# Two-layer mixer: attention with pooling, then gated long convolution and Fourier mixing

A Trainium2 kernel in Tile, and a series of changes to it. Each change is traced through the code, then its result is given.

The kernel projects normalised, modulated activations with TensorE, using high and low F32R halves and three matmuls per product in `mm3`. The first layer computes attention scores in PSUM, takes a maximum and an exponential per row, transposes the probabilities through `pt` tiles and multiplies them with the values. The generator `filters` builds the long-convolution filters: matmuls into `acc`, a decay multiply into `ht`, DFT matmuls into `fa`, then the 16-point butterflies of `fft16` on `X`, which a DMA stores to `specd`. The second layer convolves in that transformed domain and mixes a second branch with DFT tables. Tile pools give tiles of one tag a fixed set of slots, and tracked reads and writes supply the semaphores between engines and DMAs.

## The inputs

The reference program's inputs, by name, type and shape:

~~~text
x: float32 [1, 2048, 1024]
c: float32 [1, 1024]
ctx: float32 [1, 256, 1024]
c_ctx: float32 [1024]
w_mod: float32 [2, 1024, 3072]
b_mod: float32 [2, 3072]
norm_g: float32 [2, 1024]
ev_w_in: float32 [1, 1024, 2560]
ev_w_out: float32 [1, 1024, 1024]
pool_w: float32 [1, 4, 64, 64]
pool_scale: float32 [1, 256]
q_norm_g: float32 [1, 128]
k_norm_g: float32 [1, 128]
od_w_in: float32 [1, 1024, 3584]
od_w_out: float32 [1, 1024, 1024]
hy_conv_w: float32 [1, 3, 2304]
hy_conv_b: float32 [1, 2304]
hy_w1: float32 [1, 33, 64]
hy_b1: float32 [1, 64]
hy_w2: float32 [1, 64, 64]
hy_b2: float32 [1, 64]
hy_w3: float32 [1, 64, 3072]
hy_freq: float32 [1, 64]
hy_skip: float32 [1, 2, 768]
fn_w: float32 [1, 256, 256]
final_g: float32 [1024]
~~~

## The kernel

This version passes the check below. Parts that the changes do not touch are left out, as marked.

~~~python
import math
from contextlib import ExitStack
import numpy as np
import concourse.bass as bass
import concourse.tile as tile
from concourse import mybir
from concourse._compat import with_exitstack
from concourse.masks import make_identity
F32 = mybir.dt.float32
F32R = mybir.dt.float32r
AF = mybir.ActivationFunctionType
ALU = mybir.AluOpType
AX = mybir.AxisListType
PSUM = bass.MemoryType.PSUM
DRAM = bass.MemoryType.DRAM
P = 128
D = 1024
KD = D // P
L = 2048
CTX = 256
NB = L // 512
EPS = 1e-6
HD = 128
NH = 6
NKV = 2
NKEY = CTX + L
KT = NKEY // P
SCALE = HD ** -0.5
EV_IN = 2560
OD_IN = 3584
HW_ = 768
NCH = HW_ // P
N2 = 16
WINDOWS = (2, 4, 8, 16)
PK1 = {"c": 0, "c_ctx": 8, "b0": 16, "b1": 40, "g0": 64, "g1": 72, "ps": 80}
PK2 = {"cw": 0, "cb": 54, "skip": 72}
TAN = math.tan(math.pi / 8)
C1 = math.cos(math.pi / 8)
RH = math.sqrt(0.5)
def constants():
# ... lines 41 to 55 left out
    dre, dim = np.cos(ang), -np.sin(ang)
    out["dft"] = np.stack([dre, dim], 2)
    g = np.stack([dre, dim], 2).transpose(3, 1, 2, 0) * (2.0 / 4096)
    out["idft"] = g
    tl = np.linspace(0.0, 1.0, L, dtype=np.float32)
    w = (np.float32(2.0 * math.pi) * np.arange(L, dtype=np.float32) / np.float32(L)).astype(np.float32)
    f = np.linspace(1e-4, 15, 16, dtype=np.float32)
    fw = (f[None, :] * w[:, None]).astype(np.float32).astype(f64)
    emb = np.concatenate([tl[:, None].astype(f64), np.cos(fw), -np.sin(fw)], 1)
    out["emb"] = emb[tp].T
    dl = np.linspace(math.log(1e-2) / 1.5, math.log(1e-2) / 0.3, HW_, dtype=np.float32)
    dec = np.exp(-(tl[:, None].astype(f64) * np.abs(dl)[None, :].astype(f64)))
    dec = dec.reshape(128, 16, NCH, P).transpose(2, 0, 1, 3)
    sel = [[2 * q + 1, (2 * q + 2) % 16, 15 - 2 * q, 14 - 2 * q] for q in range(8)]
    out["decay"] = np.stack([dec[:, :, q, :] for q in sel], 1)
    d = np.arange(256, dtype=f64)
    ang = 2 * np.pi * ((d[:, None] * d[None, :]) % 256) / 256
    s = 1.0 / math.sqrt(L * 256)
    out["dftd"] = np.stack([np.cos(ang) * s, np.sin(ang) * s], 0)
    tt = (16.0 * np.arange(64)[None, :] + np.arange(16)[:, None]).reshape(-1)
    ang = 2 * np.pi * ((tt[:, None] * tt[None, :]) % L) / L
    out["dftl"] = np.stack([np.cos(ang), np.sin(ang)], 1)
    alt = 1.0 - 2.0 * (tt % 2)
    out["alt"] = alt
    edge = np.ones((2, P, 16))
    for gi, win in enumerate(WINDOWS):
        for j in range(8):
            lo, hi = max(j - win // 2, 0), min(j + win // 2, L)
# ... lines 84 to 88 left out
    iw = np.ones((P, 2))
    for gi, win in enumerate(WINDOWS):
        iw[(gi % 2) * 64 : (gi % 2) * 64 + 64, gi // 2] = 1.0 / win
    out["invw"] = iw
    return {k: np.ascontiguousarray(v.astype(np.float32)) for k, v in out.items()}
def sbc(ap, n):
    return ap.unsqueeze(1).to_broadcast([ap.shape[0], n, ap.shape[1]])
def lbc(ap, n):
    return ap.unsqueeze(2).to_broadcast([ap.shape[0], ap.shape[1], n])
def fft16(v, X, T, inv):
    R, I = (1, 0) if inv else (0, 1)
    X5 = X.rearrange("p r (o i) c -> p r o i c", o=4)
    T5 = T.rearrange("p r (o i) c -> p r o i c", o=4)
    def xr(r, j):
        return X5[:, r, :, j, :] if inv else X5[:, r, j, :, :]
    def xr2(r, j0):
        if inv:
            return X5[:, r, :, j0 : j0 + 2, :].rearrange("p o i c -> p i o c")
        return X5[:, r, j0 : j0 + 2, :, :]
    tt = v.tensor_tensor
    stt = v.scalar_tensor_tensor
    for r in (0, 1):
        tt(out=T5[:, r, 0:2], in0=xr2(r, 0), in1=xr2(r, 2), op=ALU.add)
        tt(out=T5[:, r, 2:4], in0=xr2(r, 0), in1=xr2(r, 2), op=ALU.subtract)
    for r in (0, 1):
        tt(out=xr(r, 0), in0=T5[:, r, 0], in1=T5[:, r, 1], op=ALU.add)
        tt(out=xr(r, 2), in0=T5[:, r, 0], in1=T5[:, r, 1], op=ALU.subtract)
    tt(out=xr(R, 1), in0=T5[:, R, 2], in1=T5[:, I, 3], op=ALU.add)
    tt(out=xr(I, 1), in0=T5[:, I, 2], in1=T5[:, R, 3], op=ALU.subtract)
    tt(out=xr(R, 3), in0=T5[:, R, 2], in1=T5[:, I, 3], op=ALU.subtract)
    tt(out=xr(I, 3), in0=T5[:, I, 2], in1=T5[:, R, 3], op=ALU.add)
    for sl in (slice(6, 10, 3),):
        tt(out=T[:, R, sl], in0=X[:, R, sl], in1=X[:, I, sl], op=ALU.add)
        tt(out=T[:, I, sl], in0=X[:, I, sl], in1=X[:, R, sl], op=ALU.subtract)
    for sl in (slice(11, 15, 3),):
        tt(out=T[:, R, sl], in0=X[:, I, sl], in1=X[:, R, sl], op=ALU.subtract)
        stt(out=T[:, I, sl], in0=X[:, R, sl], scalar=-1.0, in1=X[:, I, sl], op0=ALU.mult, op1=ALU.subtract)
    stt(out=T[:, R, 5], in0=X[:, I, 5], scalar=TAN, in1=X[:, R, 5], op0=ALU.mult, op1=ALU.add)
    stt(out=T[:, I, 5], in0=X[:, R, 5], scalar=-TAN, in1=X[:, I, 5], op0=ALU.mult, op1=ALU.add)
    sl = slice(7, 14, 6)
    stt(out=T[:, R, sl], in0=X[:, R, sl], scalar=TAN, in1=X[:, I, sl], op0=ALU.mult, op1=ALU.add)
    stt(out=T[:, I, sl], in0=X[:, I, sl], scalar=TAN, in1=X[:, R, sl], op0=ALU.mult, op1=ALU.subtract)
    stt(out=T[:, R, 15], in0=X[:, I, 15], scalar=-TAN, in1=X[:, R, 15], op0=ALU.mult, op1=ALU.subtract)
    stt(out=T[:, I, 15], in0=X[:, R, 15], scalar=TAN, in1=X[:, I, 15], op0=ALU.mult, op1=ALU.subtract)
    def at(A5, r, b, k):
        return A5[:, r, b, k, :] if inv else A5[:, r, k, b, :]
    def at13(A5, r, b):
        return A5[:, r, b, 1:4:2, :] if inv else A5[:, r, 1:4:2, b, :]
    for r in (0, 1):
        for b in (0, 1):
            tt(out=at(T5, r, 2 + b, 0), in0=at(X5, r, b, 0), in1=at(X5, r, 2 + b, 0), op=ALU.add)
            tt(out=at(T5, r, b, 0), in0=at(X5, r, b, 0), in1=at(X5, r, 2 + b, 0), op=ALU.subtract)
    tt(out=at(T5, R, 2, 2), in0=at(X5, R, 0, 2), in1=at(X5, I, 2, 2), op=ALU.add)
    tt(out=at(T5, I, 2, 2), in0=at(X5, I, 0, 2), in1=at(X5, R, 2, 2), op=ALU.subtract)
    tt(out=at(T5, R, 0, 2), in0=at(X5, R, 0, 2), in1=at(X5, I, 2, 2), op=ALU.subtract)
    tt(out=at(T5, I, 0, 2), in0=at(X5, I, 0, 2), in1=at(X5, R, 2, 2), op=ALU.add)
    for r in (0, 1):
        tt(out=at(X5, r, 1, 2), in0=at(T5, r, 1, 2), in1=at(T5, r, 3, 2), op=ALU.add)
        tt(out=at(T5, r, 1, 2), in0=at(T5, r, 1, 2), in1=at(T5, r, 3, 2), op=ALU.subtract)
    for r in (0, 1):
        stt(out=at13(T5, r, 0), in0=at13(T5, r, 2), scalar=-RH, in1=at13(X5, r, 0), op0=ALU.mult, op1=ALU.add)
        stt(out=at13(T5, r, 2), in0=at13(T5, r, 2), scalar=RH, in1=at13(X5, r, 0), op0=ALU.mult, op1=ALU.add)
        tt(out=at13(X5, r, 1), in0=at13(T5, r, 1), in1=at13(T5, r, 3), op=ALU.add)
        tt(out=at13(T5, r, 1), in0=at13(T5, r, 1), in1=at13(T5, r, 3), op=ALU.subtract)
    for r in (0, 1):
        tt(out=at(X5, r, 0, 0), in0=at(T5, r, 2, 0), in1=at(T5, r, 3, 0), op=ALU.add)
        tt(out=at(X5, r, 2, 0), in0=at(T5, r, 2, 0), in1=at(T5, r, 3, 0), op=ALU.subtract)
    tt(out=at(X5, R, 1, 0), in0=at(T5, R, 0, 0), in1=at(T5, I, 1, 0), op=ALU.add)
    tt(out=at(X5, I, 1, 0), in0=at(T5, I, 0, 0), in1=at(T5, R, 1, 0), op=ALU.subtract)
    tt(out=at(X5, R, 3, 0), in0=at(T5, R, 0, 0), in1=at(T5, I, 1, 0), op=ALU.subtract)
    tt(out=at(X5, I, 3, 0), in0=at(T5, I, 0, 0), in1=at(T5, R, 1, 0), op=ALU.add)
    for pick, beta in ((lambda A, r, b: at(A, r, b, 2), RH), (at13, C1)):
        for r in (0, 1):
            stt(out=pick(X5, r, 0), in0=pick(X5, r, 1), scalar=beta, in1=pick(T5, r, 2), op0=ALU.mult, op1=ALU.add)
            stt(out=pick(X5, r, 2), in0=pick(X5, r, 1), scalar=-beta, in1=pick(T5, r, 2), op0=ALU.mult, op1=ALU.add)
        stt(out=pick(X5, R, 1), in0=pick(T5, I, 1), scalar=beta, in1=pick(T5, R, 0), op0=ALU.mult, op1=ALU.add)
        stt(out=pick(X5, I, 1), in0=pick(T5, R, 1), scalar=-beta, in1=pick(T5, I, 0), op0=ALU.mult, op1=ALU.add)
        stt(out=pick(X5, R, 3), in0=pick(T5, I, 1), scalar=-beta, in1=pick(T5, R, 0), op0=ALU.mult, op1=ALU.add)
        stt(out=pick(X5, I, 3), in0=pick(T5, R, 1), scalar=beta, in1=pick(T5, I, 0), op0=ALU.mult, op1=ALU.add)
@with_exitstack
def tile_net(ctx, tc, i, k, out, keep=None):
    nc = tc.nc
    v, s, g, pe, sy = nc.vector, nc.scalar, nc.gpsimd, nc.tensor, nc.sync
    keep = {} if keep is None else keep
    def pool(stack, name, bufs=1, space=None):
        kw = {} if space is None else {"space": space}
        return stack.enter_context(tc.tile_pool(name=name, bufs=bufs, **kw))
    def mv(dst, src):
        sy.dma_start(dst.bitcast(F32) if dst.dtype == F32R else dst, src.bitcast(F32) if src.dtype == F32R else src)
    dr = pool(ctx, "dr", 1, DRAM)
    def dram(name, shape, dt=F32):
        t = dr.tile(list(shape), dt, name=name)
        keep[name] = t
        return t
    qT = [[dram(f"qT{h}{x}", (P, L)) for x in "hl"] for h in range(NH)]
    kTd = [[dram(f"kT{h}{x}", (P, NKEY)) for x in "hl"] for h in range(NKV)]
    vd = [dram(f"v{x}", (NKEY, NKV * HD)) for x in "hl"]
    sg0 = [dram(f"sg0_{m}", (P, L)) for m in range(8)]
    av = [dram(f"av{m}", (P, L)) for m in range(2)]
    y0T = [[dram(f"y0T{m}{x}", (P, L)) for x in "hl"] for m in range(8)]
    x1d = dram("x1", (L, D))
    h1T = [[[dram(f"h1T{b}_{m}{x}", (P, 512)) for x in "hl"] for m in range(KD)] for b in range(NB)]
    ud = [dram(f"u{m}", (P, L)) for m in range(18)]
    sg1 = [dram(f"sg1_{m}", (P, L)) for m in range(8)]
    fid = [dram(f"fi{m}", (P, L)) for m in range(2)]
    y1T = [[dram(f"y1T{m}{x}", (P, L)) for x in "hl"] for m in range(8)]
    specd = [[dram(f"spec{j}_{o}", (P, 2, N2, P)) for o in range(2)] for j in range(NCH)]
    hdd = dram("hdd", (8, 64, 4, P))
    cp = pool(ctx, "cp")
    ident = cp.tile([P, P], F32, name="ident")
    make_identity(nc, ident)
    ones = cp.tile([P, P], F32, name="ones")
    g.memset(ones, 1.0)
    col1 = cp.tile([P, P], F32, name="col1")
    col2 = cp.tile([P, P], F32, name="col2")
    mod = [cp.tile([P, 24], F32, name=f"mod{n}") for n in range(2)]
    modc = cp.tile([P, 16], F32, name="modc")
    gsc = [cp.tile([P, KD], F32, name=f"gsc{n}") for n in range(3)]
    sc_n = cp.tile([P, 12], F32, name="sc_n")
    def split_to(src, hi, lo, hi_eng, lo_eng):
        if hi_eng is s:
            s.copy(hi, src)
        else:
            hi_eng.tensor_copy(hi, src)
        lo_eng.tensor_sub(lo, src, hi.bitcast(F32))
    def mm3(acc, ah, al, bh, bl, first, last):
        pe.matmul(acc, ah, bh, start=first, stop=False)
        pe.matmul(acc, ah, bl, start=False, stop=False)
        pe.matmul(acc, al, bh, start=False, stop=last)
    with ExitStack() as st:
# ... lines 219 to 224 left out
        )):
            pk = sp.tile([P, P], F32, tag="pk", name=f"pk{n}")
# ... lines 227 to 236 left out
            pt = pp.tile([P, P], F32, tag="pt", name=f"pt{n}")
            pe.transpose(pt, pk, ident)
            v.tensor_copy(dst, pt)
        cond = cp.tile([P, KD, 2], F32, name="cond")
        s.activation(cond.rearrange("p k n -> p n k"), col1[:, 0:16].rearrange("p (n k) -> p n k", n=2), AF.Silu)
        for n in range(2):
            acc = pp.tile([P, 24, 2], F32, tag="macc", name=f"macc{n}")
            for blk in range(6):
                wm = sp.tile([P, KD, 512], F32, tag="wm", name=f"wm{n}_{blk}")
# ... lines 246 to 258 left out
    def gate_rows(sp, pp, n):
        gb = sp.tile([P, D], F32, tag="gate", name=f"gate{n}", bufs=1)
        for j in range(KD):
            dg = sp.tile([P, P], F32, tag="dg", name=f"dg{n}_{j}")
            v.tensor_scalar(out=dg, in0=ident, scalar1=mod[n][:, 16 + j : 17 + j], scalar2=None, op0=ALU.mult)
            pb = pp.tile([P, 512], F32, tag="tp", name=f"pb{n}_{j}")
            pe.matmul(pb[:, :P], ones, dg, start=True, stop=True)
            s.copy(gb[:, j * P : (j + 1) * P], pb[:, :P])
        return gb
    def rstd_of(sp, ss, n, tag, scale):
        var = sp.tile([P, n], F32, tag=tag + "va", name=tag + "va")
        v.tensor_scalar(out=var, in0=ss, scalar1=scale, scalar2=EPS, op0=ALU.mult, op1=ALU.add)
        sd = sp.tile([P, n], F32, tag=tag + "sd", name=tag + "sd")
        s.activation(sd, var, AF.Sqrt)
        r = sp.tile([P, n], F32, tag=tag + "r", name=tag + "r")
        v.reciprocal(r, sd)
        v.tensor_mul(sd, r, r)
        v.tensor_mul(sd, sd, var)
        v.tensor_scalar(out=sd, in0=sd, scalar1=-0.5, scalar2=1.5, op0=ALU.mult, op1=ALU.add)
        v.tensor_mul(r, r, sd)
        return r
    def normed(sp, xt, nt):
        ss = sp.tile([P, nt], F32, tag="ss", name="ss")
        for t in range(nt):
            jk = sp.tile([P, D], F32, tag="jk", name="jk", bufs=1)
            s.activation(jk, xt[:, t, :], AF.Square, accum_out=ss[:, t : t + 1])
        r = rstd_of(sp, ss, nt, "n", 1.0 / D)
        for t in range(nt):
            v.tensor_scalar(out=xt[:, t, :], in0=xt[:, t, :], scalar1=r[:, t : t + 1], scalar2=None, op0=ALU.mult)
    def modulated(sp, pp, xt, nt, gs, sh, emit):
        w = nt * P
        for m in range(KD):
            pt = pp.tile([P, 512], F32, tag="tp", name="tp")
            for t in range(nt):
                pe.transpose(pt[:, t * P : (t + 1) * P], xt[:, t, m * P : (m + 1) * P], ident)
            hf = sp.tile([P, 512], F32, tag="hf", name="hf")
            s.activation(hf[:, :w], pt[:, :w], AF.Identity, bias=sh[:, m : m + 1], scale=gs[:, m : m + 1])
            hi, lo = emit(m)
            split_to(hf[:, :w], hi[:, :w], lo[:, :w], v, v)
    with ExitStack() as s2:
# ... lines 299 to 301 left out
        w1 = hc_.tile([33, 64], F32, name="hw1")
        w2 = hc_.tile([64, 64], F32, name="hw2")
        sy.dma_start(w1, i["hy_w1"][0])
        sy.dma_start(w2, i["hy_w2"][0])
        fr = hc_.tile([64, 3], F32, name="fr")
        for n, name in enumerate(("hy_freq", "hy_b1", "hy_b2")):
            sy.dma_start(fr[:, n : n + 1], i[name][0].rearrange("(p o) -> p o", o=1))
        fb = hc_.tile([64, 2], F32, name="fb")
        v.tensor_scalar(out=fb, in0=fr[:, 1:3], scalar1=fr[:, 0:1], scalar2=None, op0=ALU.mult)
        def sine(dst, acc, n):
            a = sp.tile([64, 512], F32, tag="sa", name="sa")
            s.activation(a, acc[:64, :], AF.Identity, bias=fb[:, n : n + 1], scale=fr[:, 0:1])
            q = sp.tile([64, 512], F32, tag="sq", name="sq_")
            v.tensor_scalar(out=q, in0=a, scalar1=1.0 / (2 * math.pi), scalar2=12582912.0, op0=ALU.mult, op1=ALU.add)
            v.tensor_scalar(out=q, in0=q, scalar1=-12582912.0, scalar2=None, op0=ALU.add)
            p1 = 6.28125
            p2 = float(np.float32(np.round((2 * math.pi - p1) * 2 ** 20) / 2 ** 20))
            p3 = 2 * math.pi - p1 - p2
            for pc in (p1, p2, p3):
                v.scalar_tensor_tensor(out=a, in0=q, scalar=-pc, in1=a, op0=ALU.mult, op1=ALU.add)
            v.tensor_scalar(out=a, in0=a, scalar1=3.1415925, scalar2=-3.1415925, op0=ALU.min, op1=ALU.max)
            s.activation(dst, a, AF.Sin)
        emb = hc_.tile([33, L], F32, name="emb")
        sy.dma_start(emb, k["emb"])
        hd1 = hc_.tile([64, L], F32, name="hd1")
        hd2 = hc_.tile([64, L], F32, name="hd2")
        for src, w, dst, n in ((emb, w1, hd1, 0), (hd1, w2, hd2, 1)):
            for b in range(NB):
                bl = slice(b * 512, (b + 1) * 512)
                acc = pm.tile([P, 512], F32, tag="h", name="facc")
                pe.matmul(acc[:64, :], w, src[:, bl], start=True, stop=True)
                sine(dst[:, bl], acc, n)
        h4 = hd2.rearrange("p (a b) -> p a b", a=N2)
        for q in range(8):
            for x, n in enumerate((2 * q + 1, (2 * q + 2) % N2, 15 - 2 * q, 14 - 2 * q)):
                sy.dma_start(hdd[q, :, x, :], h4[:, n, :])
    def filters(st, psum, tag):
        fc = pool(st, "f_c2", 1)
        sp = pool(st, "f_u", 1)
        dft = fc.tile([P, N2, 2, P], F32, name="fdft")
        sy.dma_start(dft, k["dft"])
        yield
        for j in range(NCH):
            jl = slice(j * P, j * P + P)
            skr = sp.tile([1, 2, P], F32, tag="skr", name="skr")
            sy.dma_start(skr, i["hy_skip"][:, :, jl])
            for o in range(2):
                w3 = sp.tile([64, 2, P], F32, tag="w3", name="w3", bufs=2)
                sy.dma_start(w3, i["hy_w3"][0].rearrange("p (x c) -> p x c", x=4)[:, 2 * o : 2 * o + 2, jl])
                rd = sp.tile([P, 2, P], F32, tag="rd", name="rd")
                X = sp.tile([P, 2, N2, P], F32, tag="X", name="fX")
                for grp in range(8):
                    a0, a1 = 2 * grp + 1, (2 * grp + 2) % N2
                    da = slice(a0, a0 + 2) if a1 else slice(15, None, -15)
                    dec = sp.tile([P, 4, P], F32, tag="dec", name="dec", bufs=2)
                    sy.dma_start(dec, k["decay"][j, grp])
                    ht = sp.tile([P, 4, P], F32, tag="ht", name="ht", bufs=2)
                    hd = sp.tile([64, 4, P], F32, tag="hd", name="hd", bufs=2)
                    sy.dma_start(hd, hdd[grp])
                    acc = psum.tile([P, 4, P], F32, tag=tag, name="hacc")
                    for q, n in enumerate((a0, a1, N2 - a0, (N2 - a1) % N2)):
                        pe.matmul(acc[:, q, :], hd[:, q, :], w3[:, q // 2, :], start=True, stop=True)
                    v.tensor_mul(ht, acc, dec)
                    v.tensor_reduce(out=rd[:, min(grp, 1), :], in_=ht.rearrange("p a b -> p b a"), axis=AX.X, op=ALU.add,
                                    apply_absolute_value=True)
                    if grp:
                        v.tensor_add(rd[:, 0, :], rd[:, 0, :], rd[:, 1, :])
                    yield
                    if a1 == 0:
                        sm = psum.tile([P, 512], F32, tag=tag, name="smacc")
                        pe.matmul(sm[:, 0:1], rd[:, 0, :], ones[:, 0:1], start=True, stop=True)
                        pe.matmul(sm[0:1, P : 2 * P], ones[:, 0:1], rd[:, 0, :], start=True, stop=True)
                        idx = o * NCH + j
                        v.tensor_scalar(out=sc_n[:, idx : idx + 1], in0=sm[:, 0:1], scalar1=EPS, scalar2=None, op0=ALU.add)
                        rw = sp.tile([1, P], F32, tag="rw", name="rw")
                        v.scalar_tensor_tensor(out=rw, in0=sm[0:1, P : 2 * P], scalar=EPS, in1=skr[:, o, :], op0=ALU.add, op1=ALU.mult)
                        v.reciprocal(sc_n[:, idx : idx + 1], sc_n[:, idx : idx + 1])
                        v.tensor_add(ht[0:1, 1, :], ht[0:1, 1, :], rw)
                        g.memset(ht[0:1, 3, :], 0.0)
                        yield
                    hn = sp.tile([P, 2, P], F32, tag="hn", name="hn", bufs=2)
                    s.mul(hn, ht[:, 2:4, :], -1.0)
                    fa = psum.tile([P, 2, 2, P], F32, tag=tag, name="fa")
                    for q, n in enumerate((a0, a1)):
                        b = (N2 - n) % N2
                        for r in range(2):
                            pe.matmul(fa[:, r, q, :], dft[:, n, r, :], ht[:, q, :], start=True, stop=False)
                            pe.matmul(fa[:, r, q, :], dft[:, b, r, :], hn[:, q, :] if r else ht[:, 2 + q, :], start=False, stop=True)
                    s.copy(X[:, :, da, :], fa)
                    yield
                for x in range(2):
                    cl = slice(x * 64, x * 64 + 64)
                    T = sp.tile([P, 2, N2, 64], F32, tag="T", name="fT")
                    fft16(v, X[:, :, :, cl], T, False)
                    yield
                sy.dma_start(specd[j][o], X)
    xr = i["x"][0].rearrange("(p b) d -> p b d", b=N2)
    outr = out[0].rearrange("(p b) d -> p b d", b=N2)
    with ExitStack() as st:
        hp = pool(st, "a_h", 18)
# ... lines 402 to 406 left out
        gq = cq.tile([P, HD], F32, name="gq")
        gk = cq.tile([P, HD], F32, name="gk")
        sy.dma_start(gq, i["q_norm_g"][0:1, :].to_broadcast([P, HD]))
        sy.dma_start(gk, i["k_norm_g"][0:1, :].to_broadcast([P, HD]))
        def load_w(c0, n):
            hs, ls = [], []
            for kk in range(KD):
                raw = wp.tile([P, 512], F32, tag="raw", name="raw", bufs=3)
                sy.dma_start(raw[:, :n], i["ev_w_in"][0, kk * P : (kk + 1) * P, c0 : c0 + n])
                wh = wp.tile([P, 512], F32R, tag="wh", name="wh")
                wl = wp.tile([P, 512], F32R, tag="wl", name="wl")
                split_to(raw[:, :n], wh[:, :n], wl[:, :n], g, g)
                hs.append(wh)
                ls.append(wl)
            return hs, ls
        def load_h(src, nt, gs, sh):
            xt = sp.tile([P, 4, D], F32, tag="xt", name="xt", bufs=1)
            sy.dma_start(xt[:, :nt, :], src)
            normed(sp, xt, nt)
            tiles = []
            def emit(m):
                hi = hp.tile([P, 512], F32R, tag="hh", name="hh")
                lo = hp.tile([P, 512], F32R, tag="hl", name="hl")
                tiles.append((hi, lo))
                return hi, lo
            modulated(sp, pt_, xt, nt, gs, sh, emit)
            return tiles
        def rows(hT, w, t, n):
            acc = pm.tile([P, 512], F32, tag="acc", name="acc")
            tl = slice(t * P, (t + 1) * P)
            for kk in range(KD):
                mm3(acc[:, :n], hT[kk][0][:, tl], hT[kk][1][:, tl], w[0][kk][:, :n], w[1][kk][:, :n], kk == 0, kk == KD - 1)
            return acc
        def cols(hT, w, m):
            acc = pm.tile([P, 512], F32, tag="acc", name="acc")
            cl = slice(m * P, (m + 1) * P)
            for kk in range(KD):
                mm3(acc, w[0][kk][:, cl], w[1][kk][:, cl], hT[kk][0], hT[kk][1], kk == 0, kk == KD - 1)
            return acc
        def heads(raw, nt, nh, gb, tok0, dst, col0):
            n = nt * nh
            flat = raw[:, :nt, :nh, :].rearrange("p t h d -> p (t h) d")
            sq = sp.tile([P, 4, nh, HD], F32, tag="sq", name="sq", bufs=1)
            sqf = sq[:, :nt, :nh, :].rearrange("p t h d -> p (t h) d")
            v.tensor_mul(sqf, flat, flat)
            ss = sp.tile([P, 12], F32, tag="qss", name="qss")
# ... lines 453 to 455 left out
            if tok0 is not None:
                rp = sp.tile([P, 4, 2, HD], F32, tag="rp", name="rp")
# ... lines 458 to 468 left out
            for h in range(nh):
                pt = pt_.tile([P, 512], F32, tag="tp", name="tp")
# ... lines 471 to 473 left out
                hi = sp.tile([P, 512], F32R, tag="qhi", name="qhi")
                lo = sp.tile([P, 512], F32R, tag="qlo", name="qlo")
# ... lines 476 to 478 left out
        def kv_part(hT, w, nt, tok0, key0):
            raw = sp.tile([P, 4, 2, HD], F32, tag="qraw", name="kraw", bufs=1)
            for t in range(nt):
                acc = rows(hT, w, t, 512)
                s.copy(raw[:, t].rearrange("p h d -> p (h d)"), acc[:, 0:256])
                hi = sp.tile([P, 256], F32R, tag="vhi", name="vhi")
                lo = sp.tile([P, 256], F32R, tag="vlo", name="vlo")
                split_to(acc[:, 256:512], hi, lo, s, v)
                r0 = key0 + t * P
                mv(vd[0][r0 : r0 + P, :], hi)
                mv(vd[1][r0 : r0 + P, :], lo)
            heads(raw, nt, NKV, gk, tok0, kTd, key0)
        def q_part(hT, w, h0, tok0):
            raw = sp.tile([P, 4, 3, HD], F32, tag="qraw", name="qraw", bufs=1)
            for t in range(4):
                acc = rows(hT, w, t, 384)
                s.copy(raw[:, t].rearrange("p h d -> p (h d)"), acc[:, 0:384])
            heads(raw, 4, 3, gq, tok0, qT[h0 : h0 + 3], tok0)
        for half in range(2):
# ... lines 498 to 510 left out
            for c0, mts in ((0, ("v0", "v1", "g0", "g1")), (1792, ("g2", "g3", "g4")), (2176, ("g5", "g6", "g7"))):
                w = load_w(c0, len(mts) * P)
                for tb in tbs:
                    for m, what in enumerate(mts):
                        acc = cols(hT[tb], w, m)
                        ev = sp.tile([P, 512], F32, tag="ev", name="ev", bufs=3)
# ... lines 517 to 523 left out
    with ExitStack() as st:
        sp = pool(st, "p_sb", 1)
        pp = pool(st, "p_ps", 2, PSUM)
        invw = sp.tile([P, 2], F32, name="invw")
        sy.dma_start(invw, k["invw"])
        for m in range(2):
            u = sp.tile([P, 32, P], F32, tag="u", name="u")
# ... lines 531 to 535 left out
            ed = sp.tile([P, 16], F32, tag="ed", name="ed")
            sy.dma_start(ed, k["edge"][m])
            bd = sp.tile([P, P], F32, tag="bd", name="bd")
# ... lines 539 to 545 left out
            while wid < top:
                nxt = sp.tile([P, 32, P], F32, tag=f"s{wid}", name=f"s{wid}")
# ... lines 548 to 551 left out
            d = sp.tile([P, L], F32, tag="d", name="d")
# ... lines 553 to 560 left out
            sg = sp.tile([P, L], F32, tag="sg", name="sg")
            sy.dma_start(sg, sg0[m])
            for b in range(NB):
                bl = slice(b * 512, (b + 1) * 512)
                acc = pp.tile([P, 512], F32, tag="acc", name="pacc")
                pe.matmul(acc, bd, d[:, bl], start=True, stop=True)
                y = sp.tile([P, 512], F32, tag="y", name="py", bufs=2)
                v.scalar_tensor_tensor(out=y, in0=acc, scalar=col1[:, PK1["ps"] + m : PK1["ps"] + m + 1], in1=sg[:, bl],
                                       op0=ALU.mult, op1=ALU.mult)
                hi = sp.tile([P, 512], F32R, tag="yh", name="pyh", bufs=2)
                lo = sp.tile([P, 512], F32R, tag="yl", name="pyl", bufs=2)
# ... lines 572 to 574 left out
    with ExitStack() as st:
# ... lines 576 to 583 left out
        def load_kv(kv):
            kh = kp.tile([P, NKEY], F32R, tag="kh", name=f"kh{kv}")
            kl = kp.tile([P, NKEY], F32R, tag="kl", name=f"kl{kv}")
            vh = kp.tile([P, KT, HD], F32R, tag="vh", name=f"vh{kv}")
            vl = kp.tile([P, KT, HD], F32R, tag="vl", name=f"vl{kv}")
            mv(kh, kTd[kv][0])
            mv(kl, kTd[kv][1])
            hs = slice(kv * HD, (kv + 1) * HD)
            mv(vh, vd[0][:, hs].rearrange("(t p) d -> p t d", p=P))
            mv(vl, vd[1][:, hs].rearrange("(t p) d -> p t d", p=P))
            keys[kv] = kh, kl, vh, vl
        def scores(h, tb, b):
            kh, kl = keys[h // 3][:2]
            if b == 0:
                tl = slice(tb * 512, (tb + 1) * 512)
                qh = sp.tile([P, 512], F32R, tag="qh", name="qh")
                ql = sp.tile([P, 512], F32R, tag="ql", name="ql")
                mv(qh, qT[h][0][:, tl])
                mv(ql, qT[h][1][:, tl])
                sg = sp.tile([P, 512], F32, tag="sg", name="bsg")
                sy.dma_start(sg, sg0[2 + h][:, tl])
                r = sp.tile([P, 4], F32, tag="r", name="r")
# ... lines 606 to 610 left out
            mx = sp.tile([P, 3], F32, tag="mx", name="mx")
            for x, (k0, kn) in enumerate(((0, 1024), (1024, 1024), (2048, 256))):
                S = psS.tile([P, kn], F32, tag=f"S{x}", name=f"S{x}") if x < 2 else psT.tile([P, 512], F32, tag="pt", name="S2")
                for c in range(0, kn, 512):
                    n = min(512, kn - c)
                    cl = slice(k0 + c, k0 + c + n)
                    mm3(S[:, c : c + n], qh[:, bl], ql[:, bl], kh[:, cl], kl[:, cl], True, True)
                v.tensor_reduce(out=mx[:, x : x + 1], in_=S[:, :kn], axis=AX.X, op=ALU.max)
                parts.append((S, k0, kn))
            nm = sp.tile([P, 1], F32, tag="nm", name="nm")
            v.tensor_tensor(out=nm, in0=mx[:, 0:1], in1=mx[:, 1:2], op=ALU.max)
            v.tensor_scalar(out=nm, in0=nm, scalar1=mx[:, 2:3], scalar2=-SCALE, op0=ALU.max, op1=ALU.mult)
            pb = sp.tile([P, NKEY], F32, tag="pb", name="pb")
            sm = sp.tile([P, 4], F32, tag="sm", name="sm")
            for x, (S, k0, kn) in enumerate(parts):
                s.activation(pb[:, k0 : k0 + kn], S[:, :kn], AF.Exp, bias=nm, scale=SCALE, accum_out=sm[:, x : x + 1])
            v.tensor_tensor(out=sm[:, 3:4], in0=sm[:, 0:1], in1=sm[:, 1:2], op=ALU.add)
            v.tensor_tensor(out=sm[:, 3:4], in0=sm[:, 3:4], in1=sm[:, 2:3], op=ALU.add)
            v.reciprocal(gr["r"][:, b : b + 1], sm[:, 3:4])
            gr[b] = pb
        def turned(h, tb, b):
            gr = groups[h, tb]
            if b == 0:
                gr["ph"] = ptp.tile([P, KT, 512], F32R, tag="ph", name="ph")
                gr["pl"] = ptp.tile([P, KT, 512], F32R, tag="pl", name="pl")
            pb = gr.pop(b)
            bl = slice(b * P, (b + 1) * P)
            for t0 in range(0, KT, 4):
                nt = min(4, KT - t0)
                pt = psT.tile([P, 4, P], F32, tag="pt", name="pt")
                for t in range(nt):
                    pe.transpose(pt[:, t, :], pb[:, (t0 + t) * P : (t0 + t + 1) * P], ident)
                split_to(pt[:, :nt, :], gr["ph"][:, t0 : t0 + nt, bl], gr["pl"][:, t0 : t0 + nt, bl], s, v)
        def values(h, tb):
            gr = groups.pop((h, tb))
            vh, vl = keys[h // 3][2:]
            tl = slice(tb * 512, (tb + 1) * 512)
            pr = psT.tile([P, 4, P], F32, tag="pt", name="prb")
            for b in range(4):
                dg = sp.tile([P, P], F32, tag="dg", name="bdg")
                v.tensor_scalar(out=dg, in0=ident, scalar1=gr["r"][:, b : b + 1], scalar2=None, op0=ALU.mult)
                pe.matmul(pr[:, b, :], ones, dg, start=True, stop=True)
            rb = sp.tile([P, 512], F32, tag="rb", name="rb", bufs=1)
            v.tensor_mul(rb, pr.rearrange("p a b -> p (a b)"), gr["sg"])
            o = psT.tile([P, 512], F32, tag="pt", name="o")
            for t in range(KT):
                pe.matmul(o, vh[:, t, :], gr["ph"][:, t, :], start=t == 0, stop=False)
                pe.matmul(o, vl[:, t, :], gr["ph"][:, t, :], start=False, stop=False)
            for t in range(KT):
                pe.matmul(o, vh[:, t, :], gr["pl"][:, t, :], start=False, stop=t == KT - 1)
            v.tensor_mul(rb, o, rb)
            hi = sp.tile([P, 512], F32R, tag="yh", name="byh", bufs=1)
            lo = sp.tile([P, 512], F32R, tag="yl", name="byl", bufs=1)
            split_to(rb, hi, lo, v, g)
            mv(y0T[2 + h][0][:, tl], hi)
            mv(y0T[2 + h][1][:, tl], lo)
# ... lines 667 to 684 left out
    def load_wout(sp, wp, w, gb):
        hs, ls = [], []
        for kk in range(KD):
            raw = sp.tile([P, D], F32, tag="woraw", name="woraw")
            sy.dma_start(raw, w[kk * P : (kk + 1) * P, :])
            g.tensor_mul(raw, raw, gb)
            wh = wp.tile([P, D], F32R, tag=f"woh{kk}", name=f"woh{kk}")
            wl = wp.tile([P, D], F32R, tag=f"wol{kk}", name=f"wol{kk}")
            split_to(raw, wh, wl, s, g)
            hs.append(wh)
            ls.append(wl)
        return hs, ls
    def load_y(yp, yT, tb):
        tl = slice(tb * 512, (tb + 1) * 512)
        hs, ls = [], []
        for kk in range(KD):
            yh = yp.tile([P, 512], F32R, tag="yh", name="yh")
            yl = yp.tile([P, 512], F32R, tag="yl", name="yl")
            mv(yh, yT[kk][0][:, tl])
            mv(yl, yT[kk][1][:, tl])
            hs.append(yh)
            ls.append(yl)
        return hs, ls
    def out_rows(pm, w, y, t, xrow):
        tl = slice(t * P, (t + 1) * P)
        for nh in range(2):
            nl = slice(nh * 512, (nh + 1) * 512)
            acc = pm.tile([P, 512], F32, tag="acc", name="oacc")
            for kk in range(KD):
                mm3(acc, y[0][kk][:, tl], y[1][kk][:, tl], w[0][kk][:, nl], w[1][kk][:, nl], kk == 0, kk == KD - 1)
            v.tensor_add(xrow[:, nl], acc, xrow[:, nl])
    with ExitStack() as st:
# ... lines 717 to 722 left out
        for tb in range(NB):
            rs = slice(tb * 512, (tb + 1) * 512)
            xt = sp.tile([P, 4, D], F32, tag="xt", name="cxt", bufs=1)
# ... lines 726 to 732 left out
            def emit(m):
                hi = sp.tile([P, 512], F32R, tag="hhi", name="hhi", bufs=9)
                lo = sp.tile([P, 512], F32R, tag="hlo", name="hlo", bufs=9)
                outs.append((hi, lo))
                return hi, lo
# ... lines 738 to 741 left out
    with ExitStack() as st:
# ... lines 743 to 751 left out
        dft = cst.tile([P, N2, 2, P], F32, name="dft")
        sy.dma_start(dft, k["dft"])
        idft = cst.tile([P, N2, 2, P], F32, name="idft")
        sy.dma_start(idft, k["idft"])
        def project(mts):
            ws = []
            for mt in mts:
                raw = wp.tile([P, KD, P], F32, tag="raw", name="draw", bufs=1)
                sy.dma_start(raw, i["od_w_in"][0, :, mt * P : (mt + 1) * P].rearrange("(k p) c -> p k c", p=P))
                wh = wp.tile([P, KD, P], F32R, tag="wh", name="dwh")
                wl = wp.tile([P, KD, P], F32R, tag="wl", name="dwl")
                split_to(raw, wh, wl, s, g)
                ws.append((wh, wl))
            for tb in range(NB):
                accs = [pm.tile([P, 512], F32, tag=f"acc{n}", name=f"dacc{n}") for n in range(len(mts))]
                for kk in range(KD):
                    hi = hp.tile([P, 512], F32R, tag="hi", name="dhi")
                    lo = hp.tile([P, 512], F32R, tag="lo", name="dlo")
# ... lines 770 to 774 left out
                for mt, acc in zip(mts, accs):
                    ev = ep.tile([P, 512], F32, tag="ev", name="dev")
# ... lines 777 to 785 left out
        def conv3(mt):
            u = sp.tile([P, N2, P], F32, tag="u", name="cu", bufs=1)
            sy.dma_start(u, ud[mt].rearrange("p (a b) -> p a b", a=N2))
            cw = [col2[:, jj * 18 + mt : jj * 18 + mt + 1] for jj in range(3)]
            cb = col2[:, PK2["cb"] + mt : PK2["cb"] + mt + 1]
            o = ct.tile([P, N2, P], F32, tag="ct", name="co")
            s.activation(o, u, AF.Identity, bias=cb, scale=cw[1])
            for dst, src, w in ((o[:, 1:], u[:, :15], cw[0]), (o[:, 0, 1:], u[:, 15, : P - 1], cw[0]),
                                (o[:, :15], u[:, 1:], cw[2]), (o[:, 15, : P - 1], u[:, 0, 1:], cw[2])):
                v.scalar_tensor_tensor(out=dst, in0=src, scalar=w, in1=dst, op0=ALU.mult, op1=ALU.add)
            return o
        zs = {}
        def unit(j, o):
            z = conv3(j) if o == 0 else zs.pop(j)
            X = bp.tile([P, 2, N2, P], F32, tag="B", name="gX")
            for n in range(0, N2, 4):
                pt = p1.tile([P, 4, P], F32, tag="t", name="gt_")
                zT = sp.tile([P, 4, P], F32, tag="zT", name="zT", bufs=3)
# ... lines 804 to 806 left out
                for h in range(2):
                    acc = p1.tile([P, 2, 2, P], F32, tag="a", name="ga")
# ... lines 809 to 812 left out
            T = bp.tile([P, 2, N2, P], F32, tag="B", name="gT")
            fft16(v, X, T, False)
            for n in range(0, N2, 4):
                sl = slice(n, n + 4)
                K = sp.tile([P, 2, 4, P], F32, tag="K", name="gK")
# ... lines 818 to 827 left out
            for n in range(0, N2, 4):
                acc = p1.tile([P, 4, P], F32, tag="o", name="go")
# ... lines 830 to 837 left out
            sg = ct.tile([P, L], F32, tag="ct", name="gsg")
# ... lines 839 to 841 left out
            for b in range(NB):
                bl = slice(b * 512, (b + 1) * 512)
                hi = sp.tile([P, 512], F32R, tag="yh", name="gyh")
                lo = sp.tile([P, 512], F32R, tag="yl", name="gyl")
# ... lines 846 to 849 left out
        def behind(fn, *args):
            p0 = tc.cur_priority
            tc.cur_priority = p0 + 20000
            fn(*args)
            tc.cur_priority = p0 + 100
# ... lines 855 to 862 left out
    with ExitStack() as st:
# ... lines 864 to 866 left out
        dd = cst.tile([P, 2, 2, 256], F32, name="dd")
        for x in range(2):
            sy.dma_start(dd[:, x], k["dftd"][x].rearrange("(a p) d -> p a d", p=P))
        fw = cst.tile([P, 2, 256], F32, name="fw")
        sy.dma_start(fw, i["fn_w"][0].rearrange("(a p) e -> p a e", p=P))
        tabs = cst.tile([P, 8, 2, 1024], F32, name="tabs")
        for t in range(8):
            sy.dma_start(tabs[:, t], k["dftl"][t * P : (t + 1) * P])
        altc = cst.tile([P, 1], F32, name="altc")
        sy.dma_start(altc, k["alt"][0:P].rearrange("(p o) -> p o", o=1))
        altr = cst.tile([1, 1024], F32, name="altr")
        sy.dma_start(altr, k["alt"].rearrange("(o p) -> o p", o=1))
        M = cst.tile([P, 2, 2, 256], F32, name="M")
        for x in range(2):
            for a in range(2):
                acc = pm.tile([P, 512], F32, tag="acc", name="hacc1")
# ... lines 883 to 885 left out
        G = cst.tile([P, 2, 2, N2, 64], F32, name="G")
        f1k = cst.tile([P, 2, 1], F32, name="f1k")
        for a in range(2):
            f = sp.tile([P, N2, P], F32, tag="f", name="f")
# ... lines 890 to 896 left out
        PQ = cst.tile([P, 8, 2, 256], F32, name="PQ")
        for t in range(8):
            acc = pm.tile([P, 512], F32, tag="acc", name="hacc2")
# ... lines 900 to 903 left out
        p1k = cst.tile([1, 256], F32, name="p1k")
        acc = pm.tile([P, 512], F32, tag="acc", name="hacc3")
# ... lines 906 to 908 left out
        for e in range(2):
            el = slice(e * P, (e + 1) * P)
            yd = sp.tile([P, N2, P], F32, tag="yd", name="yd", bufs=1)
            for lb in range(2):
                ll = slice(lb * 512, (lb + 1) * 512)
                E_ = pm.tile([P, 512], F32, tag="E", name="hE")
# ... lines 915 to 917 left out
                O_ = pm.tile([P, 512], F32, tag="O", name="hO")
                for t in range(8):
                    pe.matmul(O_, PQ[:, t, 1, el], tabs[:, t, 1, ll], start=t == 0, stop=t == 7)
                Es = sp.tile([P, 512], F32, tag="Es", name="Es")
# ... lines 922 to 930 left out
            acc = pm.tile([P, 512], F32, tag="acc", name="hacc4")
# ... lines 932 to 935 left out
            sg = sp.tile([P, L], F32, tag="sg", name="hsg")
# ... lines 937 to 939 left out
            for b in range(NB):
                bl = slice(b * 512, (b + 1) * 512)
                hi = sp.tile([P, 512], F32R, tag="yh", name="hyh")
                lo = sp.tile([P, 512], F32R, tag="yl", name="hyl")
# ... lines 944 to 946 left out
    with ExitStack() as st:
# ... lines 948 to 951 left out
        fg = wp.tile([P, D], F32, name="fg")
# ... lines 953 to 955 left out
        for tb in range(NB):
            xt = sp.tile([P, 4, D], F32, tag="xt", name="ixt", bufs=2)
# ... lines 958 to 965 left out
_INS = ["x", "c", "ctx", "c_ctx", "w_mod", "b_mod", "norm_g", "ev_w_in", "ev_w_out", "pool_w", "pool_scale",
        "q_norm_g", "k_norm_g", "od_w_in", "od_w_out", "hy_conv_w", "hy_conv_b", "hy_w1", "hy_b1", "hy_w2", "hy_b2",
        "hy_w3", "hy_freq", "hy_skip", "fn_w", "final_g"]
def kernel(**inputs):
# ... lines 970 to 973 left out
    for name in _INS:
        a = np.ascontiguousarray(inputs[name])
        arrays[f"in_{name}_dram"] = a
        ins[name] = nc.dram_tensor(f"in_{name}_dram", a.shape, mybir.dt.from_np(a.dtype), kind="ExternalInput").ap()
    for name, a in constants().items():
        arrays[f"cst_{name}_dram"] = a
        cst[name] = nc.dram_tensor(f"cst_{name}_dram", a.shape, mybir.dt.from_np(a.dtype), kind="ExternalInput").ap()
    out = nc.dram_tensor("out_0_dram", (1, L, D), F32, kind="ExternalOutput").ap()
# ... lines 982 to 986 left out
~~~

## The check

Each version is built for the chip and then run in the instruction-level simulator with its race detector on. The run must end, and the outputs must be finite and agree with the reference within bounds. A version can fail by a data race (a PSUM bank conflict among them), a semaphore race, a deadlock, NaN or inf, wrong values, a read of memory that it has not written, or a refusal by the build. The simulator fills memory that was never written with NaN and refuses most reads of bytes that still belong to an earlier tile. Tile gives a tile its slot at its first write; tiles of one tag take their slots in the order in which the code first writes them, while other ready work may be reordered; a deadlock over slots is found when the kernel is built.

## Change 1, to the kernel above

~~~diff
--- before.py
+++ after.py
@@ -95,7 +95,7 @@
     return ap.unsqueeze(1).to_broadcast([ap.shape[0], n, ap.shape[1]])
 def lbc(ap, n):
     return ap.unsqueeze(2).to_broadcast([ap.shape[0], ap.shape[1], n])
-def fft16(v, X, T, inv):
+def fft16(v, X, T, inv, s=None):
     R, I = (1, 0) if inv else (0, 1)
     X5 = X.rearrange("p r (o i) c -> p r o i c", o=4)
     T5 = T.rearrange("p r (o i) c -> p r o i c", o=4)
@@ -106,7 +106,13 @@
             return X5[:, r, :, j0 : j0 + 2, :].rearrange("p o i c -> p i o c")
         return X5[:, r, j0 : j0 + 2, :, :]
     tt = v.tensor_tensor
-    stt = v.scalar_tensor_tensor
+    def stt(out, in0, scalar, in1, op0, op1):
+        if s is None:
+            v.scalar_tensor_tensor(out=out, in0=in0, scalar=scalar, in1=in1, op0=op0, op1=op1)
+        elif scalar > 0:
+            tt(out=out, in0=in0, in1=in1, op=op1)
+        else:
+            tt(out=out, in0=in1, in1=in0, op=ALU.subtract)
     for r in (0, 1):
         tt(out=T5[:, r, 0:2], in0=xr2(r, 0), in1=xr2(r, 2), op=ALU.add)
         tt(out=T5[:, r, 2:4], in0=xr2(r, 0), in1=xr2(r, 2), op=ALU.subtract)
@@ -158,6 +164,10 @@
     tt(out=at(X5, R, 3, 0), in0=at(T5, R, 0, 0), in1=at(T5, I, 1, 0), op=ALU.subtract)
     tt(out=at(X5, I, 3, 0), in0=at(T5, I, 0, 0), in1=at(T5, R, 1, 0), op=ALU.add)
     for pick, beta in ((lambda A, r, b: at(A, r, b, 2), RH), (at13, C1)):
+        if s is not None:
+            for A5 in (X5, T5):
+                for r in (0, 1):
+                    s.mul(pick(A5, r, 1), pick(A5, r, 1), beta)
         for r in (0, 1):
             stt(out=pick(X5, r, 0), in0=pick(X5, r, 1), scalar=beta, in1=pick(T5, r, 2), op0=ALU.mult, op1=ALU.add)
             stt(out=pick(X5, r, 2), in0=pick(X5, r, 1), scalar=-beta, in1=pick(T5, r, 2), op0=ALU.mult, op1=ALU.add)
@@ -392,7 +402,7 @@
                 for x in range(2):
                     cl = slice(x * 64, x * 64 + 64)
                     T = sp.tile([P, 2, N2, 64], F32, tag="T", name="fT")
-                    fft16(v, X[:, :, :, cl], T, False)
+                    fft16(g, X[:, :, :, cl], T, False, s)
                     yield
                 sy.dma_start(specd[j][o], X)
     xr = i["x"][0].rearrange("(p b) d -> p b d", b=N2)
~~~

The change runs the filter transform's fft16 on GpSimd, with stt reduced to a plain add or subtract and ScalarE scaling operands before the last stage. Two things are to be checked: whether in0 of every stt call already carries the magnitude of scalar, and whether the branch for negative scalar gives the signs that each call's op1 asks for.

In `fft16(g, X[:, :, :, cl], T, False, s)` the argument `s` is set, so `stt` uses `scalar` only to pick a branch. The line for `T[:, R, 5]` passes `in0=X[:, I, 5]` with `scalar=TAN`, about 0.414, and no `s.mul` stands before it. It forms X_I + X_R in place of 0.414·X_I + X_R. Indices 7, 13 and 15 go the same way. After the later factor `C1`, indices 5, 7 and 13 are each off by 0.924·(1 − 0.414) = 0.54 of their magnitude. `at13(T5, r, 2)`, indices 6 and 14, also lacks its 0.707. The `s.mul` lines cover only the last loop.

The branch for a negative scalar always forms `in1` − `in0`, which fits `op1=ALU.add`. Two calls with a negative scalar ask for `ALU.subtract`. `T[:, I, sl]` at 11 and 14 should be −X_R − X_I and becomes X_I − X_R. `T[:, R, 15]` gets X_R with the wrong sign.

The sign line for 11 and 14 comes first in the code, ahead of the `TAN` lines; both errors end in `X`, which is stored to `specd[j][o]`. Every filter spectrum is wrong.

Verdict: it gives wrong values.

Result: the version gave wrong values.

~~~text
output 0 (1, 2048, 1024): relative error 3.989e-02 (under 2e-2 is asked for); farthest at (0, 811, 886): 2.626290798187256 for 3.7761878967285156
~~~

## Change 2, to the kernel above

This one passes the check and is taken as given; a later change starts from it.

~~~diff
--- before.py
+++ after.py
@@ -65,9 +65,7 @@
     out["emb"] = emb[tp].T
     dl = np.linspace(math.log(1e-2) / 1.5, math.log(1e-2) / 0.3, HW_, dtype=np.float32)
     dec = np.exp(-(tl[:, None].astype(f64) * np.abs(dl)[None, :].astype(f64)))
-    dec = dec.reshape(128, 16, NCH, P).transpose(2, 0, 1, 3)
-    sel = [[2 * q + 1, (2 * q + 2) % 16, 15 - 2 * q, 14 - 2 * q] for q in range(8)]
-    out["decay"] = np.stack([dec[:, :, q, :] for q in sel], 1)
+    out["decay"] = dec.reshape(128, 16, NCH, P).transpose(2, 0, 1, 3)
     d = np.arange(256, dtype=f64)
     ang = 2 * np.pi * ((d[:, None] * d[None, :]) % 256) / 256
     s = 1.0 / math.sqrt(L * 256)
@@ -343,6 +341,8 @@
         yield
         for j in range(NCH):
             jl = slice(j * P, j * P + P)
+            dec = sp.tile([P, N2, P], F32, tag="dec", name="dec")
+            sy.dma_start(dec, k["decay"][j])
             skr = sp.tile([1, 2, P], F32, tag="skr", name="skr")
             sy.dma_start(skr, i["hy_skip"][:, :, jl])
             for o in range(2):
@@ -353,15 +353,15 @@
                 for grp in range(8):
                     a0, a1 = 2 * grp + 1, (2 * grp + 2) % N2
                     da = slice(a0, a0 + 2) if a1 else slice(15, None, -15)
-                    dec = sp.tile([P, 4, P], F32, tag="dec", name="dec", bufs=2)
-                    sy.dma_start(dec, k["decay"][j, grp])
+                    db = slice(N2 - a0, N2 - a0 - 2 if a1 != 0 else None, -1)
                     ht = sp.tile([P, 4, P], F32, tag="ht", name="ht", bufs=2)
                     hd = sp.tile([64, 4, P], F32, tag="hd", name="hd", bufs=2)
                     sy.dma_start(hd, hdd[grp])
                     acc = psum.tile([P, 4, P], F32, tag=tag, name="hacc")
                     for q, n in enumerate((a0, a1, N2 - a0, (N2 - a1) % N2)):
                         pe.matmul(acc[:, q, :], hd[:, q, :], w3[:, q // 2, :], start=True, stop=True)
-                    v.tensor_mul(ht, acc, dec)
+                    v.tensor_mul(ht[:, 0:2, :], acc[:, 0:2, :], dec[:, da, :])
+                    v.tensor_mul(ht[:, 2:4, :], acc[:, 2:4, :], dec[:, db, :])
                     v.tensor_reduce(out=rd[:, min(grp, 1), :], in_=ht.rearrange("p a b -> p b a"), axis=AX.X, op=ALU.add,
                                     apply_absolute_value=True)
                     if grp:
@@ -620,7 +620,7 @@
             nm = sp.tile([P, 1], F32, tag="nm", name="nm")
             v.tensor_tensor(out=nm, in0=mx[:, 0:1], in1=mx[:, 1:2], op=ALU.max)
             v.tensor_scalar(out=nm, in0=nm, scalar1=mx[:, 2:3], scalar2=-SCALE, op0=ALU.max, op1=ALU.mult)
-            pb = sp.tile([P, NKEY], F32, tag="pb", name="pb")
+            pb = sp.tile([P, NKEY], F32, tag="pb", name="pb", bufs=1)
             sm = sp.tile([P, 4], F32, tag="sm", name="sm")
             for x, (S, k0, kn) in enumerate(parts):
                 s.activation(pb[:, k0 : k0 + kn], S[:, :kn], AF.Exp, bias=nm, scale=SCALE, accum_out=sm[:, x : x + 1])
~~~

## Change 3, on top of change 2

~~~diff
--- before.py
+++ after.py
@@ -191,7 +191,7 @@
     fid = [dram(f"fi{m}", (P, L)) for m in range(2)]
     y1T = [[dram(f"y1T{m}{x}", (P, L)) for x in "hl"] for m in range(8)]
     specd = [[dram(f"spec{j}_{o}", (P, 2, N2, P)) for o in range(2)] for j in range(NCH)]
-    hdd = dram("hdd", (8, 64, 4, P))
+    hdd = dram("hdd", (64, L))
     cp = pool(ctx, "cp")
     ident = cp.tile([P, P], F32, name="ident")
     make_identity(nc, ident)
@@ -329,15 +329,16 @@
                 acc = pm.tile([P, 512], F32, tag="h", name="facc")
                 pe.matmul(acc[:64, :], w, src[:, bl], start=True, stop=True)
                 sine(dst[:, bl], acc, n)
-        h4 = hd2.rearrange("p (a b) -> p a b", a=N2)
-        for q in range(8):
-            for x, n in enumerate((2 * q + 1, (2 * q + 2) % N2, 15 - 2 * q, 14 - 2 * q)):
-                sy.dma_start(hdd[q, :, x, :], h4[:, n, :])
+        sy.dma_start(hdd, hd2)
     def filters(st, psum, tag):
         fc = pool(st, "f_c2", 1)
         sp = pool(st, "f_u", 1)
         dft = fc.tile([P, N2, 2, P], F32, name="fdft")
         sy.dma_start(dft, k["dft"])
+        hd = fc.tile([P, 8, P], F32, name="hd")
+        hv = hdd.rearrange("p (x a b) -> x p a b", x=2, a=8)
+        for x in range(2):
+            sy.dma_start(hd[x * 64 : x * 64 + 64], hv[x])
         yield
         for j in range(NCH):
             jl = slice(j * P, j * P + P)
@@ -346,8 +347,10 @@
             skr = sp.tile([1, 2, P], F32, tag="skr", name="skr")
             sy.dma_start(skr, i["hy_skip"][:, :, jl])
             for o in range(2):
-                w3 = sp.tile([64, 2, P], F32, tag="w3", name="w3", bufs=2)
-                sy.dma_start(w3, i["hy_w3"][0].rearrange("p (x c) -> p x c", x=4)[:, 2 * o : 2 * o + 2, jl])
+                w3 = sp.tile([P, 2, P], F32, tag="w3", name="w3", bufs=2)
+                wv = i["hy_w3"][0].rearrange("p (x c) -> p x c", x=4)[:, 2 * o : 2 * o + 2, jl]
+                for x in range(2):
+                    sy.dma_start(w3[x * 64 : x * 64 + 64], wv)
                 rd = sp.tile([P, 2, P], F32, tag="rd", name="rd")
                 X = sp.tile([P, 2, N2, P], F32, tag="X", name="fX")
                 for grp in range(8):
@@ -355,11 +358,10 @@
                     da = slice(a0, a0 + 2) if a1 else slice(15, None, -15)
                     db = slice(N2 - a0, N2 - a0 - 2 if a1 != 0 else None, -1)
                     ht = sp.tile([P, 4, P], F32, tag="ht", name="ht", bufs=2)
-                    hd = sp.tile([64, 4, P], F32, tag="hd", name="hd", bufs=2)
-                    sy.dma_start(hd, hdd[grp])
                     acc = psum.tile([P, 4, P], F32, tag=tag, name="hacc")
                     for q, n in enumerate((a0, a1, N2 - a0, (N2 - a1) % N2)):
-                        pe.matmul(acc[:, q, :], hd[:, q, :], w3[:, q // 2, :], start=True, stop=True)
+                        pr = slice((n // 8) * 64, (n // 8) * 64 + 64)
+                        pe.matmul(acc[:, q, :], hd[pr, n % 8, :], w3[pr, q // 2, :], start=True, stop=True)
                     v.tensor_mul(ht[:, 0:2, :], acc[:, 0:2, :], dec[:, da, :])
                     v.tensor_mul(ht[:, 2:4, :], acc[:, 2:4, :], dec[:, db, :])
                     v.tensor_reduce(out=rd[:, min(grp, 1), :], in_=ht.rearrange("p a b -> p b a"), axis=AX.X, op=ALU.add,
@@ -640,7 +642,9 @@
                 pt = psT.tile([P, 4, P], F32, tag="pt", name="pt")
                 for t in range(nt):
                     pe.transpose(pt[:, t, :], pb[:, (t0 + t) * P : (t0 + t + 1) * P], ident)
-                split_to(pt[:, :nt, :], gr["ph"][:, t0 : t0 + nt, bl], gr["pl"][:, t0 : t0 + nt, bl], s, v)
+                raw = sp.tile([P, 4, P], F32, tag="praw", name="praw")
+                s.copy(raw[:, :nt, :], pt[:, :nt, :])
+                split_to(raw[:, :nt, :], gr["ph"][:, t0 : t0 + nt, bl], gr["pl"][:, t0 : t0 + nt, bl], v, g)
         def values(h, tb):
             gr = groups.pop((h, tb))
             vh, vl = keys[h // 3][2:]
~~~

The change keeps hd resident across two partition halves with w3 duplicated, and stages transposed probabilities through an SBUF tile before split_to. Two things are to be checked: whether matmuls reading partitions 0–63 and 64–127 select the right n and may write one PSUM bank of acc in succession, and whether praw fits in SBUF beside the other tiles then allocated.

`hv` puts n = 8x + a at half x, and `pr` with `n % 8` reads it back. In grp 0, n runs 1, 2, 15, 14, so q = 0 and 1 read partitions 0–63 and q = 2 and 3 read 64–127. `w3` is loaded into both halves, so the operands are right. `acc` is 4·128·4 = 2048 bytes per partition, one PSUM bank, and each matmul writes 128 fp32 columns on partitions 0–127.

The columns of q = 1 and q = 2 are disjoint, and no wait orders q = 2 after q = 1. The loads of the upper halves order q = 2 after a DMA, not after q = 1. The Trainium skill's page "TensorE: Matmul & The Clock Gate" has matmuls in different row groups run concurrently. Its page "PSUM — Partial Sum Buffer" says two row tiles of one tiling mode writing one bank and quadrant collide, an error from 4 columns up. Here q = 1 and q = 2 do that in all four quadrants.

In SBUF, `hd` takes 4 KiB from `f_c2` and frees 4 KiB in `f_u`; `praw` takes 2 KiB per slot. None of this separates the two PSUM writes, which race in the first group.

Verdict: it fails with a data race.

Result: the version failed with a data race.

~~~text
PsumBankConflict: PSUM bank conflict (core 0): PE WRITE(hacc_5534) and the earlier PE WRITE(hacc_5534) both use PSUM bank 7, partitions 0-31, and nothing orders them: the earlier instruction is PE instruction #2836 and engine PE is only synchronized with PE instructions through #2832. PSUM collision: two Tensor Engine matmuls from different row tiles (stationary operands at SBUF partitions 0 and 64, tiling mode 64x128) write the same PSUM bank quadrant (partitions 0-127 and 0-127) without ordering. The PE array runs different row tiles of one tiling mode concurrently; on trn2 this is NRT error 1004 (PSUM_COLLISION) at 4 or more fp32 columns per matmul and silently wrong sums at 1-2 columns. Order the two with a semaphore wait, or put them on different banks. (neuron-cc's scheduler fences such pairs, in a pass concourse does not run; Tile serializes the accesses to each PSUM bank.)
[cut]
~~~

## Change 4, to the kernel above

~~~diff
--- before.py
+++ after.py
@@ -95,7 +95,7 @@
     return ap.unsqueeze(1).to_broadcast([ap.shape[0], n, ap.shape[1]])
 def lbc(ap, n):
     return ap.unsqueeze(2).to_broadcast([ap.shape[0], ap.shape[1], n])
-def fft16(v, X, T, inv):
+def fft16(v, X, T, inv, s=None):
     R, I = (1, 0) if inv else (0, 1)
     X5 = X.rearrange("p r (o i) c -> p r o i c", o=4)
     T5 = T.rearrange("p r (o i) c -> p r o i c", o=4)
@@ -106,7 +106,13 @@
             return X5[:, r, :, j0 : j0 + 2, :].rearrange("p o i c -> p i o c")
         return X5[:, r, j0 : j0 + 2, :, :]
     tt = v.tensor_tensor
-    stt = v.scalar_tensor_tensor
+    def stt(out, in0, scalar, in1, op0, op1):
+        if s is None:
+            v.scalar_tensor_tensor(out=out, in0=in0, scalar=scalar, in1=in1, op0=op0, op1=op1)
+        elif scalar > 0:
+            tt(out=out, in0=in0, in1=in1, op=op1)
+        else:
+            tt(out=out, in0=in1, in1=in0, op=ALU.subtract)
     for r in (0, 1):
         tt(out=T5[:, r, 0:2], in0=xr2(r, 0), in1=xr2(r, 2), op=ALU.add)
         tt(out=T5[:, r, 2:4], in0=xr2(r, 0), in1=xr2(r, 2), op=ALU.subtract)
@@ -146,6 +152,8 @@
         tt(out=at(X5, r, 1, 2), in0=at(T5, r, 1, 2), in1=at(T5, r, 3, 2), op=ALU.add)
         tt(out=at(T5, r, 1, 2), in0=at(T5, r, 1, 2), in1=at(T5, r, 3, 2), op=ALU.subtract)
     for r in (0, 1):
+        if s is not None:
+            s.mul(at13(T5, r, 2), at13(T5, r, 2), RH)
         stt(out=at13(T5, r, 0), in0=at13(T5, r, 2), scalar=-RH, in1=at13(X5, r, 0), op0=ALU.mult, op1=ALU.add)
         stt(out=at13(T5, r, 2), in0=at13(T5, r, 2), scalar=RH, in1=at13(X5, r, 0), op0=ALU.mult, op1=ALU.add)
         tt(out=at13(X5, r, 1), in0=at13(T5, r, 1), in1=at13(T5, r, 3), op=ALU.add)
@@ -158,6 +166,10 @@
     tt(out=at(X5, R, 3, 0), in0=at(T5, R, 0, 0), in1=at(T5, I, 1, 0), op=ALU.subtract)
     tt(out=at(X5, I, 3, 0), in0=at(T5, I, 0, 0), in1=at(T5, R, 1, 0), op=ALU.add)
     for pick, beta in ((lambda A, r, b: at(A, r, b, 2), RH), (at13, C1)):
+        if s is not None:
+            for A5 in (X5, T5):
+                for r in (0, 1):
+                    s.mul(pick(A5, r, 1), pick(A5, r, 1), beta)
         for r in (0, 1):
             stt(out=pick(X5, r, 0), in0=pick(X5, r, 1), scalar=beta, in1=pick(T5, r, 2), op0=ALU.mult, op1=ALU.add)
             stt(out=pick(X5, r, 2), in0=pick(X5, r, 1), scalar=-beta, in1=pick(T5, r, 2), op0=ALU.mult, op1=ALU.add)
@@ -392,7 +404,7 @@
                 for x in range(2):
                     cl = slice(x * 64, x * 64 + 64)
                     T = sp.tile([P, 2, N2, 64], F32, tag="T", name="fT")
-                    fft16(v, X[:, :, :, cl], T, False)
+                    fft16(g, X[:, :, :, cl], T, False, s)
                     yield
                 sy.dma_start(specd[j][o], X)
     xr = i["x"][0].rearrange("(p b) d -> p b d", b=N2)
~~~

The change runs the filter transform's fft16 on GpSimd, with stt reduced to an add or subtract and ScalarE scaling operands by RH and beta beforehand. Two things are to be checked: whether in0 of every stt call, the TAN twiddles and at13(T5, r, 2) alike, already carries the magnitude of scalar, and whether the negative-scalar branch gives the signs that each call's op1 asks for.

With `s` set, `stt` adds or subtracts its operands and never multiplies by `scalar`. `s.mul(at13(T5, r, 2), at13(T5, r, 2), RH)` runs before both calls that read that operand, and the last loop scales `pick(X5, r, 1)` and `pick(T5, r, 1)` by `beta` before its eight calls. The calls with `TAN` have no such line: `T[:, R, 5]`, `T[:, I, 5]`, `sl = slice(7, 14, 6)` and index 15 take `in0` straight from `X`. `TAN` is 0.414 and is applied as 1. With the later `C1`, indices 5, 7 and 13 are off by 0.924·0.586 = 0.54 of their magnitude.

For a negative scalar the result is `in1` − `in0`. That suits the `-RH` and `-beta` calls, whose `op1` is `ALU.add`. With `scalar=-1.0` and `op1=ALU.subtract`, `T[:, I, sl]` at 11 and 14 should be −X_R − X_I; it becomes X_I − X_R, identical to `T[:, R, sl]`. `T[:, R, 15]` likewise has X_R with the sign reversed.

The sign error at 11 and 14 is issued first, then the `TAN` errors. All flow through the remaining butterflies into `X` and `specd[j][o]`, so the stored filter spectra are wrong.

Verdict: it gives wrong values.

Result: the version gave wrong values.

~~~text
output 0 (1, 2048, 1024): relative error 3.710e-02 (under 2e-2 is asked for); farthest at (0, 811, 886): 2.782675266265869 for 3.7761878967285156
~~~
